# A change to a kernel

A Trainium2 kernel in raw Bass. Each change is traced through the code before it is run; then its result is given, and at the end why.

## The inputs

From the reference program:

~~~python
D_MODEL = 1024
BATCH = 1
SEQ = 512
DEPTH = 2
GRID_W = 64
CTX_LEN = 256
EPS = 1e-6
NEG_INF = -1e30
NA_HEADS = 8
NA_HEAD_DIM = 64
NA_WIDTH = NA_HEADS * NA_HEAD_DIM
NA_WIN_ROWS = 8
NA_WIN_COLS = 16
NA_COL_BLOCK = 16
NA_KEY_COLS = 32
SG_GROUPS = 4
SG_GROUP_DIM = 128
SG_WIDTH = SG_GROUPS * SG_GROUP_DIM
SG_CHUNK = 128
MLA_HEADS = 8
MLA_Q_RANK = 256
MLA_KV_RANK = 128
MLA_NOPE_DIM = 64
MLA_ROPE_DIM = 32
MLA_V_DIM = 64
MLA_QK_DIM = MLA_NOPE_DIM + MLA_ROPE_DIM
MLA_BLOCK = 128
ROPE_BASE = 10000.0
N_BRANCHES = 3
BRANCH_WIDTH = 512
PEER_HEADS = 8
PEER_KEYS = 128
PEER_EXPERTS = PEER_KEYS * PEER_KEYS
PEER_QUERY_DIM = 256
PEER_HALF = PEER_QUERY_DIM // 2
PEER_TOPK = 16
PEER_TOKEN_BLOCK = 128
IN_COLS = 3 * NA_WIDTH + MLA_Q_RANK + MLA_KV_RANK + MLA_ROPE_DIM + 2 * SG_WIDTH + N_BRANCHES * D_MODEL
kernel_name = "hybrid_na_sgmlp_mla_peer_diffusion_block"
~~~

The reference program's inputs, by name, type and shape:

~~~text
x: float32 [1, 512, 1024]
c: float32 [1, 1024]
ctx: float32 [1, 256, 1024]
c_ctx: float32 [1024]
w_mod: float32 [2, 1024, 6144]
b_mod: float32 [2, 6144]
g_norm1: float32 [2, 1024]
w_in: float32 [2, 1024, 6048]
na_g_q: float32 [2, 64]
na_g_k: float32 [2, 64]
na_rpb: float32 [2, 8, 15, 31]
sg_g: float32 [2, 512]
sg_w: float32 [2, 4, 128, 128]
sg_b: float32 [2, 4, 128]
mla_g_cq: float32 [2, 256]
mla_w_uq: float32 [2, 256, 768]
mla_g_ckv: float32 [2, 128]
mla_w_uk: float32 [2, 128, 512]
mla_w_uv: float32 [2, 128, 512]
mla_g_qn: float32 [2, 64]
mla_g_qr: float32 [2, 32]
mla_g_kn: float32 [2, 64]
mla_g_kr: float32 [2, 32]
w_branch: float32 [2, 3, 512, 1024]
w_out: float32 [2, 1024, 1024]
g_norm2: float32 [2, 1024]
peer_w_q: float32 [2, 1024, 2048]
peer_k1: float32 [2, 128, 128]
peer_k2: float32 [2, 128, 128]
peer_u: float32 [2, 16384, 1024]
peer_v: float32 [2, 16384, 1024]
~~~

## The kernel

This version passes the check below. Parts that the changes do not touch are left out, as marked.

~~~python
import concourse.bass as bass
from concourse import mybir
from contextlib import ExitStack
import numpy as np
P = 128
D, SEQ, CTX, LAYERS = 1024, 512, 256, 2
T = CTX + SEQ
N = 256
DK = D // P
EPS = 1e-6
GRID_W, ROWS = 64, SEQ // 64
HEADS, HD = 8, 64
NA_W = HEADS * HD
WIN_R, WIN_C = 8, 16
# ... lines 15 to 20 left out
C_U = C_KR + ROPE
C_SV = C_U + SG_W
C_GATE = C_SV + SG_W
PH, PK, TOPK, NEXP = 8, 128, 16, 128 * 128
# ... lines 25 to 31 stand in the diff
BG_STEP = 4.2
def constants():
    f = np.float32
    ident = np.eye(P, dtype=f)
    ones = np.full((P, P), 1.0 / D, f)
    rot = np.zeros((P, P), f)
# ... lines 38 to 40 left out
    t = np.arange(SEQ)
    nf = ROPE // 4
    inv = (np.float32(10000.0) ** (-np.arange(nf, dtype=f) / np.float32(nf))).astype(f)
    ang = np.concatenate([(t // GRID_W).astype(f)[:, None] * inv, (t % GRID_W).astype(f)[:, None] * inv], -1)
    cs = np.zeros((P, 2, SEQ), f)
# ... lines 46 to 52 stand in the diff
    half = np.zeros((P, 64), f)
    half[np.arange(P), np.arange(P) % 64] = 1.0
    sel = np.zeros((P, 4, 66), f)
    sel[:64, 0, 32] = sel[64:, 0, 33] = 1.0 / 64
    sel[:64, 1, 32] = 1.0 / 64
    sel[64:96, 1, 33] = 1.0 / 32
    sel[:, 2, 32] = 1.0 / KV_RANK
# ... lines 60 to 66 stand in the diff
    ALU, ACT, AX = mybir.AluOpType, mybir.ActivationFunctionType, mybir.AxisListType
    u_rows = peer_u.rearrange("l e d -> (l e) d")
    v_rows = peer_v.rearrange("l e d -> (l e) d")
    with ExitStack() as stack:
        def sb(name, shape, dt=F):
            return stack.enter_context(nc.sbuf_tensor(name, shape, dt))[tuple(slice(None) for _ in shape)]
        def sem(name):
            return stack.enter_context(nc.semaphore(name))
        X = sb("X", [P, DK, T])
        consts = sb("consts", [P, N_CONST])
        ident = consts[:, 0:P]
        ones = consts[:, P:2 * P]
        rot = consts[:, 2 * P:3 * P]
        o = 3 * P
# ... lines 81 to 90 stand in the diff
        modraw = [smalls[:, l, 0:48] for l in range(LAYERS)]
        gain_of = [smalls[:, l, 48:80] for l in range(LAYERS)]
        modcs = sb("modc", [P, LAYERS, 48, 2])
        modc_of = [modcs[:, l] for l in range(LAYERS)]
# ... lines 95 to 103 stand in the diff
        vals = sb("vals", [P, 2, 32])
        dots = sb("dots", [P, 2, TOPK])
        zarg = sb("zarg", [P, 2, TOPK])
        tanh = sb("tanh", [P, 2, TOPK])
        wgt = sb("wgt", [P, 2, TOPK])
        dg = sb("dg", [P, DG_RING, 64])
        kT = sb("kT", [P, 2, PK])
        scores = sb("scores", [P, 2, 16, PK])
        h2T = sb("h2T", [P, DK, N])
# ... lines 113 to 126 stand in the diff
        dig = sb("dig", [P, 2, 16], U32)
        digit = sb("digit", [P, 2, 16])
        expert = sb("expert", [P, 2, 16])
        gsum = sb("gsum", [P, 2])
# ... lines 131 to 134 left out
        def at(off, n):
            assert off + n <= R_LEN
            return region[:, off:off + n]
        def at3(off, a, n):
            return at(off, a * n).rearrange("p (a n) -> p a n", a=a)
        nakc, vnac = at3(0, 4, 256), at3(1024, 2, 512)
        nakl, vnal = at3(2048, 4, 512), at3(4096, 4, 512)
        ckvT, krT = at(6144, T), at(6912, T)
        aT = [at3(7680, 4, N), at3(7680, 4, N), at3(8704, 4, N)]
        hT_kq = at3(7680, DK, N)
        naq = [at3(9728, 4, N), at3(9728, 4, N), at3(10752, 4, N)]
# ... lines 146 to 159 stand in the diff
        sig, prod = at3(E, 3, N), at3(E + 768, 2, N)
        vg = at3(E + 1280, 2, 512)
        sgtmp = at3(E + 2304, 2, 512)
        bsb = at3(E + 3328, 4, P)
        qr = at3(E + 3840, 2, N)
# ... lines 165 to 178 left out
        nsq_ready = sem("nsq_ready")
        xn_ready = sem("xn_ready")
# ... lines 181 to 195 left out
        dve_chain = sem("dve_chain")
        act_chain = sem("act_chain")
        u_full = [sem(f"u_full{s}") for s in range(U_RING)]
        v_full = [sem(f"v_full{s}") for s in range(V_RING)]
# ... lines 200 to 211 left out
        misc_free = sem("misc_free")
# ... lines 213 to 217 left out
        loads, load_at, released = [], {}, {}
        def add_load(name, src):
            load_at[name] = len(loads)
# ... lines 221 to 227 stand in the diff
            bgs["front"] += 1
            plan.append(("topk", u, part) if part < 4 else ((("gnorm", u), ("relay", u), ("index", u))[part - 4]))
        def misc_clear():
            if bgs["front"] % 7 == 6:
# ... lines 232 to 238 stand in the diff
                if r == 0 and u % PH == 0:
                    misc_clear()
# ... lines 241 to 253 stand in the diff
                if r == 0:
                    plan.append(("wgt", u))
                plan.append(("diag", u, r))
                bgs["g"] += 1
            if bgs["a"] < bgs["d"] - lag:
                u, r = divmod(bgs["a"], PAIRS)
                plan.append(("sum", u, r))
                bgs["a"] += 1
                if r == 7 and u % PH == PH - 1:
                    misc_clear()
                    plan.append(("tail", u // PH))
                did = True
            return did
        def emit(step, cost=0.0):
            plan.append(step)
            owed[0] += cost
            while owed[0] >= BG_STEP:
                owed[0] -= BG_STEP
                if not bg_step():
                    owed[0] = 0.0
        def until_tail(tile):
# ... lines 275 to 282 stand in the diff
            emit(("fence", fences[0]))
        mods = []
        def some_mods(n):
            for _ in range(n):
                if mods:
                    l, c = mods.pop(0)
                    for hf in range(2):
                        add_load((l, "mod", c, hf), w_mod[l, c, hf])
                    emit(("modr", l, c), 1.2)
                    if c not in (0, 8):
                        emit(("modt", l, c - 1), 0.4)
                    if c in (7, 23):
                        emit(("modt", l, c), 0.4)
                        emit(("gains", l, 0 if c == 7 else 1))
        def item(key, raws, p0, p1, picks, row, spread, gains, dest, rope=None, load=None):
            return dict(key=key, raws=raws, p0=p0, p1=p1, pick=picks, row=row, spread=spread, gain=gains, dest=dest,
                        rope=rope, load=load)
        def run_batch(l, s, name, items, cost, between=None):
            for i, it in enumerate(items):
                if it["load"] is not None and it["load"][0] not in load_at:
                    add_load(*it["load"])
                emit(("raw", l, name, i), cost)
                if i:
                    emit(("stat", l, name, i - 1))
            emit(("stat", l, name, len(items) - 1))
            emit(("root", l, name))
            if between is not None:
                between()
            for i, it in enumerate(items):
                emit(("spread", l, name, i), 0.5)
                if i and items[i - 1]["rope"] is not None:
                    emit(("rope", l, name, i - 1), 0.4)
            if items[-1]["rope"] is not None:
# ... lines 316 to 321 stand in the diff
            emit(("h_wait", "kq"))
            loc = t0 - CTX
            kdst = nakc if s == 0 else nakl[:, :, loc:loc + N]
            items = []
            for what, g, dst, src in ((("q", G_Q, naq[s], w_q), ("k", G_K, kdst, w_k)) if queries else (("k", G_K, kdst, w_k),)):
                for ch in range(4):
                    r = len(items) * 2
                    items.append(item((l, s, what, ch), [("h", DK, P)], 0, P, [(SEL_64, 0, P)], r,
                                      [(0, 64, r), (64, P, r + 1)], [g], dst[:, ch, :],
                                      load=((l, s, what, ch), src[l, ch])))
            r = len(items) * 2
            items.append(item((l, s, "ckv"), [("h", DK, P)], 0, P, [(SEL_KV, 0, P)], r, [(0, P, r)], [G_CKV],
                              ckvT[:, t0:t0 + N], load=((l, s, "ckv"), w_ckv[l, 0])))
# ... lines 335 to 340 stand in the diff
                for c in range(4):
                    add_load((l, s, "v", c), w_v[l, c])
                emit(("values", l, s), 14.0)
                some_mods(4)
            run_batch(l, s, name, items, 3.9, values)
        def run_units(l, s, kind, units, cost, extra=None):
            n = len(units)
            for i in range(n + 3):
                if i < n:
                    if units[i]["bias"] is not None:
                        add_load(("bias", units[i]["bias"]), None)
                    emit(("score", l, s, kind, i), cost)
                if 1 <= i <= n:
                    emit(("scale", l, s, kind, i - 1))
                if 2 <= i < n + 2:
                    emit(("turn", l, s, kind, i - 2))
                if 3 <= i:
                    emit(("mixv", l, s, kind, i - 3))
                if extra is not None:
# ... lines 360 to 363 left out
        def na_stage(l, segments):
            units = []
            for s in segments:
                for t in (0, 1):
                    for h in range(HEADS):
                        p0, ch = 64 * (h % 2), h // 2
                        rows, cols = slice(p0, p0 + 64), slice(64 * h, 64 * h + 64)
                        un = dict(key=(l, s, "na", t, h), q=naq[s][rows, ch, t * P:(t + 1) * P], po=p0,
                                  dest=aT[s][rows, ch, t * P:(t + 1) * P], bias=None)
                        if s:
                            un["k"] = [(nakl[rows, ch, :], 512), (nakc[rows, ch, :], 256)]
                            un["v"] = [vnal[:, a, cols] for a in range(4)] + [vnac[:, a, cols] for a in range(2)]
                            un["bias"] = len(bias_order)
                            bias_order.append((fences[0], un["key"], na_bias[l, h, 2 * (s - 1) + t]))
                        else:
                            un["k"] = [(nakc[rows, ch, :], 256)]
                            un["v"] = [vnac[:, a, cols] for a in range(2)]
                        units.append(un)
# ... lines 382 to 399 stand in the diff
                items, r = [], 0
                for hh in range(4):
                    items.append(item((l, s, "mq", grp, hh), [("cq", 2, QK, hh * QK, 4 * QK)], 0, QK, [(SEL_QK, 0, QK)], r,
                                      [(0, 64, r), (64, 96, r + 1)], [G_QQ], qm[0:QK, hh, :],
                                      rope=qm[64:96, hh, :] if s else None, load=((l, s, "uq", grp), None)))
                    r += 2
                for hh in range(4):
                    for k0 in range(0, nk, N):
                        items.append(item((l, s, "mk", grp, hh, k0), [("ckv", k0, 64, hh * 64)], 0, 64, [(SEL_64, 0, 64)], r,
                                          [(0, 64, r)], [G_KN], km[0:64, hh, k0:k0 + N], load=((l, s, "uk", grp), None)))
                        r += 1
                assert r <= 32
                name = ("hd", s, grp)
                batches[(l, name)] = items
                def values(grp=grp):
                    for m in range(nk // N):
                        emit(("vm", l, s, grp, m), 1.0)
                run_batch(l, s, name, items, 1.4, values)
                units = []
                for t in (0, 1):
                    for hh in range(4):
# ... lines 421 to 423 left out
                        ks = [(km[0:QK, hh, 0:512], 512), (km[0:QK, hh, 512:768], 256)] if s else [(km[0:QK, hh, 0:N], N)]
                        units.append(dict(key=(l, s, "mla", t, h), q=qm[0:QK, hh, t * P:(t + 1) * P], po=p0, k=ks, bias=None,
                                          v=[vm[:, a, cols] for a in range(nk // P)],
                                          dest=mT[p0:p0 + 64, h // 2, t * P:(t + 1) * P]))
# ... lines 428 to 434 stand in the diff
                emit(("gu", l, s, ch), 3.5)
            for c in range(4):
                add_load((l, s, "sv", c), w_sv[l, c])
            emit(("gv", l, s), 14.0)
            for b in range(3):
                if b == 1:
                    add_load((l, s, "sgw"), sg_w[l])
                    bsb_no[(l, s)] = (len(bsb_no) + 1, fences[0])
                    for t in (0, 1):
                        emit(("mix", l, s, t), 1.6)
                    emit(("gated", l, s))
                for ch in range(8):
                    add_load((l, s, "gt", b, ch), w_gate[l, 8 * b + ch])
                    emit(("gt", l, s, b, ch), 3.5)
                    if ch % 2 == 0:
                        add_load((l, s, "wb", b, ch // 2), w_branch[l, b, ch // 2])
                    emit(("br", l, s, b, ch), 1.8)
                    if ch % 2:
                        some_mods(2)
            for ch in range(8):
# ... lines 455 to 462 stand in the diff
                if cc < 16:
                    add_load((l, s, "pq", cc), w_pq[l, cc])
# ... lines 465 to 472 stand in the diff
        for l in range(LAYERS):
            tile0 = 0 if l == 0 else 6
            if l:
# ... lines 476 to 486 left out
            for s in (A_S, B_S):
# ... lines 488 to 491 left out
            na_stage(l, (A_S, B_S))
            fence()
            for s in (A_S, B_S):
# ... lines 495 to 502 left out
        misc_no = {}
        block = stack.enter_context(nc.Block())
        def whole(eng, key):
            b, turn = jobs[key]
            eng.wait_ge(bank_full[b], turn + 1)
            return bank(b)
        def emptied(eng, key):
            b, turn = jobs[key]
            eng.wait_ge(bank_free[b], turn + 1)
        def frees(ins, key):
            ins.then_inc(bank_free[jobs[key][0]], 1)
# ... lines 514 to 525 left out
        def _(pe):
# ... lines 527 to 579 left out
            def misc_job(kind):
# ... lines 581 to 583 left out
                if m:
                    pe.wait_ge(misc_free, m)
# ... lines 586 to 588 left out
            for step in plan:
# ... lines 590 to 615 left out
                elif op == "norm":
# ... lines 617 to 619 left out
                    pe.wait_ge(nsq_ready, cnt["nsq"])
                    for k in range(DK):
                        ins = nc.tensor.matmul(bk[:, 0:N], ones, sqn[:, k, :], start=(k == 0), stop=(k == DK - 1))
                    fills(ins, key)
                elif op == "h_wait":
# ... lines 625 to 627 left out
                elif op == "raw":
                    _, l, name, i = step
                    items = batches[(l, name)]
                    it = items[i]
# ... lines 632 to 637 left out
                    w = weights(it["load"][0])
                    spec = it["raws"][0]
                    p0, p1 = it["p0"], it["p1"]
                    if spec[0] == "h":
                        for k in range(DK):
# ... lines 643 to 649 stand in the diff
                                                   start=(k == 0), stop=(k == 1))
                    else:
                        ins = nc.tensor.matmul(bk[p0:p1, 0:N], w[:, spec[3]:spec[3] + spec[2]], ckvT[:, spec[1]:spec[1] + N],
                                               start=True, stop=True)
                    fills(ins, key)
                    if it["key"][2] != "mk":
                        last_by_bank(it["load"][0], key)
                elif op == "stat":
                    _, l, name, i = step
                    items = batches[(l, name)]
                    it = items[i]
# ... lines 661 to 663 left out
                    off = 32 - it["row"]
                    ins = nc.tensor.matmul(bank(cnt["held"])[0:32, 0:N], sel_of[which][q0:q1, off:off + 32],
                                           sq[q0:q1, i % 3, :], start=(i == 0), stop=(i == len(items) - 1),
                                           skip_group_check=True)
                    if i == len(items) - 1:
                        fills(ins, (l, name, "stat"))
                        cnt["held"] = None
                elif op == "spread":
                    _, l, name, i = step
                    it = batches[(l, name)][i]
# ... lines 674 to 710 left out
                elif op == "score":
                    _, l, s, kind, i = step
# ... lines 713 to 719 left out
                elif op == "turn":
                    _, l, s, kind, i = step
# ... lines 722 to 733 left out
                elif op == "mixv":
                    _, l, s, kind, i = step
# ... lines 736 to 772 left out
                elif op == "out":
                    _, l, s, ch = step
                    if ch == 0:
                        cnt["mg"] += 1
                        pe.wait_ge(merged_done, cnt["mg"])
                    feature((l, s, "out", ch), (l, s, "wo", ch), merged)
                elif op == "pq":
                    _, l, s, cc = step
                    feature((l, s, "pq", cc), (l, s, "pq", cc), h2T)
                elif op == "sc":
                    _, l, s, cc = step
# ... lines 784 to 816 left out
                elif op == "sum":
                    _, u, r = step
                    p = PAIRS * u + r
                    tile = u // PH
                    first, last = p % (PAIRS * PH) == 0, p % (PAIRS * PH) == PAIRS * PH - 1
# ... lines 822 to 824 left out
                    for g in range(2):
                        n = 2 * p + g
                        pe.wait_ge(v_full[n % V_RING], 16 * (n // V_RING + 1))
                    for a in range(2):
                        for g in range(2):
                            n = 2 * p + g
                            ins = nc.tensor.matmul(bank(ACC[a])[64 * g:64 * g + 64, :], dg[:, n % DG_RING, :],
                                                   vb[:, n % V_RING, a * 512:(a + 1) * 512], start=first, stop=last,
                                                   tile_position=(0, 64 * g), skip_group_check=True)
                    ins.then_inc(v_used, 1)
                elif op == "tail":
                    tile = step[1]
                    pe.wait_ge(acc_copied, 2 * tile + 2)
                    for hf in range(2):
                        bk = misc_job(("tail", tile, hf))
                        for j in range(4):
                            ins = nc.tensor.transpose(bk[:, j * P:(j + 1) * P], tokout[:, 4 * hf + j, :], ident)
                        ins.then_inc(misc_full, 1)
        @block.scalar
# ... lines 844 to 850 stand in the diff
                ins.then_inc(act_chain, 1)
                act.wait_ge(act_chain, chain[0])
            act.wait_ge(c_in, 16)
            act.wait_ge(cs_zero, 1)
            link(nc.scalar.activation(cS[:, :, 0:2], cT[:, :, :], ACT.Sigmoid))
# ... lines 856 to 859 left out
            for step in plan:
                op = step[0]
                if op == "modr":
                    _, l, n = step
                    key = (l, "modr", n)
                    bk = whole(act, key)
                    if cnt["mod"] >= 2:
                        whole(act, mod_keys[-2])
                    frees(nc.scalar.activation(modrow[:, cnt["mod"] % 2, :], bk[:, 0:256], ACT.Copy), key)
                    emptied(act, key)
# ... lines 870 to 889 stand in the diff
                    dst, sh = hT_of[kind], 24 if w else 0
                    for k in range(DK):
                        cnt["xn"] += 1
                        act.wait_ge(xn_ready, cnt["xn"])
                        ins = nc.scalar.activation(dst[:, k, :], dst[:, k, :], ACT.Identity,
                                                   scale=gscale[:, l, w, strm, k:k + 1],
                                                   bias=modc_of[l][:, sh + k, strm:strm + 1])
                    ins.then_inc(h_ready, 1)
                elif op == "raw":
                    _, l, name, i = step
                    it = batches[(l, name)][i]
                    p0, p1, g = it["p0"], it["p1"], it["gain"][0]
                    key = it["key"] + ("raw",)
                    bk = whole(act, key)
                    nc.scalar.activation(sq[p0:p1, i % 3, :], bk[p0:p1, 0:N], ACT.Square).then_inc(sq_ready, 1)
                    frees(nc.scalar.activation(it["dest"], bk[p0:p1, 0:N], ACT.Copy, scale=gain_of[l][p0:p1, g:g + 1]), key)
                elif op == "root":
                    _, l, name = step
                    key = (l, name, "stat")
                    bk = whole(act, key)
                    if last_spread[0] is not None:
                        whole(act, last_spread[0])
                    last_spread[0] = batches[(l, name)][-1]["key"] + ("spread",)
                    frees(nc.scalar.activation(rs[0:32, :], bk[0:32, 0:N], ACT.Sqrt, bias=epsc[0:32, 0:1]), key)
                elif op == "values":
                    _, l, s = step
                    dst = vnac if s == 0 else vnal
# ... lines 917 to 929 left out
                elif op == "vm":
                    _, l, s, grp, m = step
                    vm = vm_l if s else vm_c
                    bk = whole(act, step)
                    frees(nc.scalar.activation(vm[:, 2 * m:2 * m + 2, :], bk.rearrange("p (a n) -> p a n", a=2), ACT.Copy), step)
                elif op == "score":
                    _, l, s, kind, i = step
# ... lines 937 to 943 left out
                    for a, (_, w) in enumerate(un["k"]):
                        dst = pr[:, i % 3, off:off + w]
# ... lines 946 to 953 left out
                elif op == "turn":
                    _, l, s, kind, i = step
# ... lines 956 to 965 left out
                elif op == "mixv":
                    _, l, s, kind, i = step
# ... lines 968 to 978 left out
                elif op == "gv":
# ... lines 980 to 986 left out
                    for t in range(2):
                        nc.scalar.activation(stats[:, t, 7:8], stats[:, t, 6:7], ACT.Sqrt, scale=1.0 / SG_W,
                                             bias=epsc[:, 0:1]).then_inc(sg_rt, 1)
# ... lines 990 to 999 left out
                elif op == "pq":
                    _, l, s, cc = step
# ... lines 1002 to 1008 left out
                elif op == "topk" and step[2] == 2:
                    u = step[1]
                    act.wait_ge(best_ready, u + 1)
                    if u >= 2:
                        act.wait_ge(misc_full, misc_no[("relay", u - 2)] + 1)
                    nc.scalar.activation(vals[:, u % 2, 16:32], best, ACT.Exp, bias=nbest,
                                         accum_out=gsum[:, u % 2:u % 2 + 1]).then_inc(gate_exp, 1)
                elif op == "head":
# ... lines 1017 to 1019 left out
                    for g in range(2):
                        for hf in range(2):
                            act.wait_ge(misc_full, misc_no[("head", tile, g, hf)] + 1)
                            nc.scalar.activation(h2cur[:, g, 512 * hf:512 * hf + 512], bank(MISC),
                                                 ACT.Copy).then_inc(misc_free, 1)
# ... lines 1025 to 1028 left out
                elif op == "diag":
# ... lines 1030 to 1033 left out
                    if p >= DG_RING // 2:
                        act.wait_ge(v_used, p - DG_RING // 2 + 1)
                    for g in range(2):
                        n = 2 * p + g
                        j = 2 * r + g
                        nc.scalar.activation(dg[:, n % DG_RING, :], half_id, ACT.Copy,
                                             scale=wgt[:, u % 2, j:j + 1]).then_inc(diag_ready, 1)
                elif op == "tail":
                    tile = step[1]
                    act.wait_ge(v_used, 64 * (tile + 1))
                    if last_tail[0] is not None:
                        act.wait_ge(misc_full, misc_no[("tail", last_tail[0], 1)] + 1)
                    last_tail[0] = tile
# ... lines 1047 to 1050 left out
        def _(dve):
            chain = [0]
            cnt = dict(sc=0, bias=0, sgt=0, sigs=0, gexp=0, kt=0)
            t_hist = []
            def link(ins):
                chain[0] += 1
                ins.then_inc(dve_chain, 1)
                dve.wait_ge(dve_chain, chain[0])
            def topk_part(u, part):
                l, t, h = unit_list[u]
                if part < 2:
                    x_ = scores[:, t % 2, 2 * h + part, :]
                    v_, i_ = topv[:, part, :], topi[:, part, :]
                    link(nc.vector.max(v_[:, 0:8], x_))
                    nc.vector.max_index(i_[:, 0:8], v_[:, 0:8], x_)
                    link(nc.vector.match_replace(wk, v_[:, 0:8], x_, NEG))
                    link(nc.vector.max(v_[:, 8:16], wk))
                    link(nc.vector.max_index(i_[:, 8:16], v_[:, 8:16], wk))
                elif part == 2:
                    c3 = cand.rearrange("p (k j) -> p k j", k=16)
                    nc.vector.tensor_copy(topif, topi[:, :, :])
                    link(nc.vector.tensor_tensor(c3, topv[:, 0, :].unsqueeze(2).broadcast_to([P, 16, 16]),
                                                 topv[:, 1, :].unsqueeze(1).broadcast_to([P, 16, 16]), ALU.add))
                    if u:
                        dve.wait_ge(gate_exp, u)
                    link(nc.vector.max(best[:, 0:8], cand))
                    nc.vector.max_index(pos[:, 0:8], best[:, 0:8], cand)
                    link(nc.vector.match_replace(cwk, best[:, 0:8], cand, NEG))
                    link(nc.vector.max(best[:, 8:16], cwk))
                    nc.vector.tensor_scalar(nbest, best[:, 0:1], -1.0, None, ALU.mult).then_inc(best_ready, 1)
                    link(nc.vector.max_index(pos[:, 8:16], best[:, 8:16], cwk))
                else:
                    nc.vector.tensor_single_scalar(dig[:, 0, :], pos[:, :], 4, ALU.logical_shift_right)
                    link(nc.vector.tensor_single_scalar(dig[:, 1, :], pos[:, :], 15, ALU.bitwise_and))
                    link(nc.vector.tensor_copy(digit, dig[:, :, :]))
                    for a in range(2):
                        link(nc.vector.tensor_tensor(oh, iota16, digit[:, a, :].unsqueeze(2).broadcast_to([P, 16, 16]),
                                                     ALU.is_equal))
                        link(nc.vector.tensor_tensor(oh, oh, topif[:, a, :].unsqueeze(1).broadcast_to([P, 16, 16]), ALU.mult))
                        link(nc.vector.tensor_reduce(expert[:, a, :], oh, axis=AX.X, op=ALU.add))
                    link(nc.vector.scalar_tensor_tensor(out=vals[:, u % 2, 0:16], in0=expert[:, 0, :], scalar=float(PK),
# ... lines 1092 to 1094 left out
            nc.vector.tensor_tensor(cS[:, :, 0:2], cS[:, :, 0:2], cT[:, :, :], ALU.mult).then_inc(c_done, 1)
            dve.wait_ge(small_in, 16)
            for l in range(LAYERS):
                for g, f in ((G_Q, 0.125), (G_QQ, float(QK) ** -0.5)):
                    link(nc.vector.tensor_scalar(gain_of[l][:, g:g + 1], gain_of[l][:, g:g + 1], f, None, ALU.mult))
            dve.wait_ge(const_in, 16)
            dve.wait_ge(x_in, 16 * 3)
            for step in plan:
                op = step[0]
                if op == "modt":
                    _, l, n = step
                    key = (l, "modt", n)
                    bk = whole(dve, key)
# ... lines 1108 to 1110 left out
                    frees(ins, key)
                    emptied(dve, key)
                elif op == "gains":
                    _, l, w = step
                    m, g = (4, G_N2) if w else (1, G_N1)
                    for strm in range(2):
                        link(nc.vector.scalar_tensor_tensor(out=gscale[:, l, w, strm, :], in0=modc_of[l][:, 8 * m:8 * m + 8, strm],
                                                            scalar=1.0, in1=gain_of[l][:, g:g + 8], op0=ALU.add, op1=ALU.mult))
# ... lines 1119 to 1130 stand in the diff
                    _, l, name = step
                    emptied(dve, (l, name, "stat"))
                    link(nc.vector.reciprocal(rs[0:32, :], rs[0:32, :]))
                    dve.sem_inc(rs_ready, 1)
                elif op == "spread":
                    _, l, name, i = step
                    it = batches[(l, name)][i]
                    key = it["key"] + ("spread",)
                    bk = whole(dve, key)
                    p0, p1 = it["p0"], it["p1"]
                    frees(nc.vector.tensor_tensor(it["dest"], it["dest"], bk[p0:p1, 0:N], ALU.mult), key)
                    if it["rope"] is not None:
                        emptied(dve, key)
                elif op == "rope":
                    _, l, name, i = step
                    it = batches[(l, name)][i]
                    key = it["key"] + ("rope",)
                    bk = whole(dve, key)
# ... lines 1149 to 1151 left out
                    frees(nc.vector.tensor_tensor(rtmp[64:96, :], bk[64:96, 0:N], sinT[64:96, c0:c0 + N], ALU.mult), key)
                    emptied(dve, key)
                    link(nc.vector.tensor_tensor(r, r, rtmp[64:96, :], ALU.add))
                    dve.sem_inc(rope_done, 1)
                elif op == "score":
                    _, l, s, kind, i = step
# ... lines 1158 to 1182 left out
                elif op == "scale":
                    _, l, s, kind, i = step
# ... lines 1185 to 1215 left out
                elif op == "br":
# ... lines 1217 to 1219 left out
                    emptied(dve, (l, s, "gt", b, ch))
                    key = (l, s, "br", b, ch)
                    bk = whole(dve, key)
                    dst = merged[:, ch, :] if b == 0 else prod[:, n % 2, :]
                    frees(nc.vector.scalar_tensor_tensor(out=dst, in0=sig[:, n % 3, :], scalar=1.0, in1=bk[:, 0:N], op0=ALU.add,
                                                         op1=ALU.mult), key)
                    if b:
                        emptied(dve, key)
                        m = merged[:, ch, :]
                        ins = nc.vector.tensor_tensor(m, m, dst, ALU.add)
                        if b == 2 and ch == 7:
                            ins.then_inc(merged_done, 1)
                elif op == "out":
                    _, l, s, ch = step
                    key = (l, s, "out", ch)
                    bk = whole(dve, key)
                    strm = 1 if s == 0 else 0
                    xx = X[:, ch, N * s:N * s + N]
                    frees(nc.vector.scalar_tensor_tensor(out=xx, in0=bk[:, 0:N], scalar=modc_of[l][:, 16 + ch, strm:strm + 1],
                                                         in1=xx, op0=ALU.mult, op1=ALU.add), key)
                elif op == "sc":
                    _, l, s, cc = step
                    key = (l, s, "sc", cc)
                    bk = whole(dve, key)
                    frees(nc.vector.tensor_copy(scores[:, :, cc, :], bk[:, 0:2 * PK].rearrange("p (t k) -> p t k", t=2)), key)
                elif op == "sc_end":
                    emptied(dve, (step[1], step[2], "sc", 15))
                elif op == "fence":
                    fence_wait(dve, step[1])
                elif op == "turn":
                    _, l, s, kind, i = step
                    if i == 0:
                        t_hist.clear()
                    t_hist.append(units_of[(l, s, kind)][i]["key"])
                elif op == "topk":
                    topk_part(step[1], step[2])
                elif op == "gnorm":
                    u = step[1]
                    dve.wait_ge(gate_exp, u + 1)
                    link(nc.vector.reciprocal(grcp, gsum[:, u % 2:u % 2 + 1]))
                    nc.vector.tensor_scalar(vals[:, u % 2, 16:32], vals[:, u % 2, 16:32], grcp, None,
                                            ALU.mult).then_inc(vals_ready, 1)
                elif op == "index":
                    u = step[1]
                    l = unit_list[u][0]
                    m = misc_no[("relay", u)]
                    dve.wait_ge(misc_full, m + 1)
                    if u >= IDX_RING:
                        dve.wait_ge(v_used, PAIRS * (u - IDX_RING + 1))
                    src = bank(MISC)[:, 0:32].rearrange("p (g q c) -> p g q c", g=2, q=2)
                    nc.vector.tensor_scalar(idx[:, u % IDX_RING, :].rearrange("p (c g) -> p g c", g=2), src[:, :, 0, :],
                                            float(l * NEXP), None, ALU.add).then_inc(idx_ready, 1)
                    nc.vector.tensor_copy(gate[:, u % IDX_RING, :].rearrange("p (c g) -> p g c", g=2),
                                          src[:, :, 1, :]).then_inc(misc_free, 1)
                elif op == "dots":
                    _, u, r = step
                    if r == 0 and u % PH == 0:
                        dve.wait_ge(misc_free, misc_no[("head", u // PH, 1, 1)] + 1)
                    for g in range(2):
                        j = 2 * r + g
                        n = TOPK * u + j
                        dve.wait_ge(u_full[n % U_RING], 16 * (n // U_RING + 1))
# ... lines 1282 to 1291 left out
                elif op == "wgt":
# ... lines 1293 to 1295 left out
                    if u >= 2:
                        dve.wait_ge(v_used, PAIRS * (u - 1))
# ... lines 1298 to 1301 left out
                elif op == "tail":
# ... lines 1303 to 1305 left out
                    for hf in range(2):
                        dve.wait_ge(misc_full, misc_no[("tail", tile, hf)] + 1)
# ... lines 1308 to 1313 left out
                        ins.then_inc(misc_free, 1)
        @block.gpsimd
        def _(pool):
            pool.memset(epsc[:, :], EPS).then_inc(eps_ready, 1)
            pool.memset(cS[:, :, :], 0.0).then_inc(cs_zero, 1)
            for step in plan:
                op = step[0]
                if op == "dots":
# ... lines 1322 to 1324 left out
                    for g in range(2):
                        j = 2 * r + g
                        n = TOPK * u + j
                        if n >= U_RING:
                            pool.wait_ge(u_used, n - U_RING + 1)
                        pool.indirect_dma_start(ub[:, n % U_RING, :], None, u_rows,
                                                bass.IndirectOffsetOnAxis(ap=idx[:, u % IDX_RING, j:j + 1], axis=0)
                                                ).then_inc(u_full[n % U_RING], 16)
                elif op == "sum":
# ... lines 1334 to 1337 left out
                    for g in range(2):
                        j = 2 * r + g
                        n = TOPK * u + j
                        pool.indirect_dma_start(vb[:, n % V_RING, :], None, v_rows,
                                                bass.IndirectOffsetOnAxis(ap=idx[:, u % IDX_RING, j:j + 1], axis=0)
                                                ).then_inc(v_full[n % V_RING], 16)
        @block.sync
        def _(sp):
            sp.dma_start(consts[:, :], const).then_inc(const_in, 16)
            sp.dma_start(cT[:, :, :], cond).then_inc(c_in, 16)
            sp.dma_start(smalls[:, :, :], columns).then_inc(small_in, 16)
            sp.dma_start(X[:, :, 0:CTX], ctx_in).then_inc(x_in, 16)
            sp.dma_start(X[:, :, CTX:CTX + N], x[:, :, 0:N]).then_inc(x_in, 16)
            sp.dma_start(X[:, :, CTX + N:T], x[:, :, N:SEQ]).then_inc(x_in, 16)
            kt_done = 0
            for name, src in loads:
                if name[0] == "bias":
# ... lines 1355 to 1361 left out
                    sp.dma_start(bias[:, nb % 2, :], rows).then_inc(bias_in[nb % 2], 16)
# ... lines 1363 to 1378 left out
            for s in (A_S, B_S):
                sp.wait_ge(misc_free, misc_no[("tail", 6 + 2 * (s - 1) + 1, 1)] + 1)
                sp.dma_start(out[:, :, N * (s - 1):N * s], X[:, :, N * s:N * (s + 1)]).then_inc(out_in, 16)
# ... lines 1382 to 1390 left out
def bias_layout(rpb):
    pad = np.pad(np.asarray(rpb), ((0, 0), (0, 0), (0, 0), (0, 1)), constant_values=-1e30)
    q, k = np.arange(SEQ), np.arange(SEQ)
    row = (k // GRID_W)[None, :] - (q // GRID_W)[:, None] + WIN_R - 1
# ... lines 1395 to 1411 left out
def kernel(**inputs):
# ... lines 1413 to 1418 left out
    def feed(name, a):
        a = _np.ascontiguousarray(a)
        arrays[name] = a
        args.append(nc.dram_tensor(name, a.shape, _mybir.dt.from_np(a.dtype), kind="ExternalInput").ap())
# ... lines 1423 to 1456 left out
    args.append(nc.dram_tensor("out_0_dram", (P, D // P, SEQ), _mybir.dt.float32, kind="ExternalOutput").ap())
# ... lines 1458 to 1461 left out
~~~

## The check

Each version is built for the chip and then run in the instruction-level simulator with its race detector on. The run must end, and the outputs must be finite and agree with the reference within bounds. A version can fail by a data race, a semaphore race, a deadlock, NaN or inf, wrong values, a read of memory that it has not written, or a refusal by the build. The simulator fills memory that was never written with NaN and refuses most reads of bytes that still belong to an earlier tile.

## Change 1, to the kernel above

~~~diff
--- before.py
+++ after.py
@@ -25,7 +25,7 @@
 NEG = -3.0e38
 GELU_C = 0.7978845608028654
 W_SLOTS, W_LEN = 5, 1024
-U_RING, V_RING, IDX_RING, DG_RING = 6, 4, 8, 8
+U_RING, V_RING, IDX_RING, DG_RING = 6, 4, 24, 8
 DIAG_LEAD, SUM_LAG = 2, 11
 PAIRS = 8
 CTX_S, A_S, B_S = 0, 1, 2
@@ -46,7 +46,7 @@
     for a in (64, 80):
         cs[a:a + 16, 0] = np.cos(ang).T
         cs[a:a + 16, 1] = np.sin(ang).T
-    iota = np.tile(np.arange(16, dtype=f)[None, None, :], (P, 16, 1))
+    iota = np.tile(np.arange(16, dtype=f)[None, :], (P, 1))
     fold = np.zeros((P, 2), f)
     for g in range(4):
         fold[32 * g, 0] = fold[32 * g + 1, 1] = 1.0
@@ -60,7 +60,7 @@
     sel[:, 3, 32] = 1.0 / Q_RANK
     return np.concatenate([ident, ones, rot, cs.reshape(P, -1), iota.reshape(P, -1), fold, half,
                            sel.reshape(P, -1)], axis=1)
-N_CONST = 3 * P + 2 * SEQ + 256 + 2 + 64 + 4 * 66
+N_CONST = 3 * P + 2 * SEQ + 16 + 2 + 64 + 4 * 66
 def program(nc, x, ctx_in, na_bias, sg_w, sg_b, peer_u, peer_v, w_mod, w_q, w_k, w_v, w_cq, w_ckv, w_kr, w_uq, w_uk,
             w_u, w_sv, w_gate, w_branch, w_out, w_pq, peer_k, cond, columns, const, out):
     F, U32 = mybir.dt.float32, mybir.dt.uint32
@@ -81,10 +81,10 @@
         cosT = consts[:, o:o + SEQ]
         sinT = consts[:, o + SEQ:o + 2 * SEQ]
         o += 2 * SEQ
-        iota16 = consts[:, o:o + 256].rearrange("p (k j) -> p k j", k=16)
-        fold = consts[:, o + 256:o + 258]
-        half_id = consts[:, o + 258:o + 322]
-        o += 322
+        iota16 = consts[:, o:o + 16].unsqueeze(1).broadcast_to([P, 16, 16])
+        fold = consts[:, o + 16:o + 18]
+        half_id = consts[:, o + 18:o + 82]
+        o += 82
         sel_of = [consts[:, o + 66 * m:o + 66 * m + 66] for m in range(4)]
         SEL_64, SEL_QK, SEL_KV, SEL_CQ = range(4)
         smalls = sb("smalls", [P, LAYERS, 80])
@@ -95,9 +95,8 @@
         G_N1, G_N2, G_Q, G_K, G_SG, G_CQ, G_CKV, G_QQ, G_KN, G_KR = 0, 8, 16, 17, 18, 22, 24, 25, 26, 27
         gscale = sb("gscale", [P, LAYERS, 2, 2, DK])
         epsc = sb("epsc", [P, 1])
-        cT = sb("cT", [P, DK, 2])
-        modrow = sb("modrow", [P, 2, 256])
-        cS = sb("cS", [P, DK, 32])
+        rn_keep = sb("rn_keep", [P, 2, N])
+        cq_keep = sb("cq_keep", [P, 2, N])
         stats = sb("stats", [P, 4, 8])
         idx = sb("idx", [P, IDX_RING, TOPK], U32)
         gate = sb("gate", [P, IDX_RING, TOPK])
@@ -113,14 +112,16 @@
         h2cur = sb("h2cur", [P, 2, D])
         ub = sb("ub", [P, U_RING, D])
         vb = sb("vb", [P, V_RING, D])
+        modrow = vb[:, 0, 0:512].rearrange("p (a n) -> p a n", a=2)
+        cS = vb[:, 0, 512:768].rearrange("p (k n) -> p k n", k=DK)
+        cT = vb[:, 0, 768:784].rearrange("p (k n) -> p k n", k=DK)
         tokout = sb("tokout", [P, DK, P])
-        wk = sb("wk", [P, PK])
         topv = sb("topv", [P, 2, 16])
         topi = sb("topi", [P, 2, 16], U32)
         topif = sb("topif", [P, 2, 16])
         cand = sb("cand", [P, 256])
         cwk = sb("cwk", [P, 256])
-        oh = sb("oh", [P, 16, 16])
+        wk, oh = cwk[:, 0:PK], cwk.rearrange("p (k j) -> p k j", k=16)
         best = sb("best", [P, 16])
         nbest = sb("nbest", [P, 1])
         pos = sb("pos", [P, 16], U32)
@@ -146,14 +147,15 @@
         hT_mla = at3(9728, DK, N)
         mT, uT = at3(9728, 4, N), at3(10752, 4, N)
         hT_mg, merged = at3(2048, DK, N), at3(4096, DK, N)
-        km_l, vm_l, qm_l, cqT_l = at3(0, 4, T), at3(3072, 6, 256), at3(4608, 4, N), at3(5632, 2, N)
-        km_c, vm_c, qm_c, cqT_c = at3(2048, 4, N), at3(3072, 2, 256), at3(4608, 4, N), at3(5632, 2, N)
+        km_l, vm_l, qm_l, cqT_b = at3(0, 4, T), at3(3072, 6, 256), at3(4608, 4, N), at3(5632, 2, N)
+        km_c, vm_c, qm_c = at3(2048, 4, N), at3(3072, 2, 256), at3(4608, 4, N)
         E = 11776
         bias = at3(E, 2, 512)
         pr = at3(E + 1024, 3, 768)
         ptr = at3(E + 3328, 2, 768)
         sqn = at3(E, DK, N)
-        rn_kq, rn_mg = at(E + 2048, N), at(E + 4352, N)
+        rn_mg = at(E + 4352, N)
+        rn_of = [rn_keep[:, 0, :], rn_keep[:, 0, :], rn_keep[:, 1, :]]
         sq = at3(E + 2304, 3, N)
         rs = at(E + 3072, N)
         rtmp = at(E + 3328, N)
@@ -221,7 +223,7 @@
             loads.append((name, src))
         plan = []
         owed = [0.0]
-        bgs = dict(avail=0, front=0, d=0, g=0, a=0)
+        bgs = dict(avail=0, front=0, d=0, g=0, a=0, rate=1)
         TILES = [(0, 0), (0, 1), (0, 2), (0, 3), (0, 4), (0, 5), (1, 2), (1, 3), (1, 4), (1, 5)]
         def topk_step():
             u, part = divmod(bgs["front"], 7)
@@ -232,7 +234,7 @@
                 topk_step()
         def bg_step():
             did = False
-            if bgs["d"] < PAIRS * PH * bgs["avail"] and bgs["d"] - bgs["a"] < SUM_LAG + 2:
+            if bgs["d"] < PAIRS * bgs["avail"] and bgs["d"] - bgs["a"] < SUM_LAG + 2:
                 u, r = divmod(bgs["d"], PAIRS)
                 while bgs["front"] < 7 * (u + 1):
                     topk_step()
@@ -241,13 +243,13 @@
                     plan.append(("head", u // PH))
                 plan.append(("dots", u, r))
                 bgs["d"] += 1
-                for _ in range(2 if bgs["front"] < 7 * (u + 2) + r else 1):
-                    if bgs["front"] < min(7 * (u + 3), 7 * PH * bgs["avail"]):
+                for _ in range(2 if bgs["front"] < 7 * (u + 2) + r else bgs["rate"]):
+                    if bgs["front"] < min(7 * (u + 2 + 8 * bgs["rate"]), 7 * bgs["avail"]):
                         topk_step()
                 if r == 7:
                     plan.append(("gelu", u))
                 did = True
-            more = bgs["d"] < PAIRS * PH * bgs["avail"]
+            more = bgs["d"] < PAIRS * bgs["avail"]
             lag = SUM_LAG if more else 0
             while bgs["g"] < min(bgs["a"] + DIAG_LEAD + 1, bgs["d"] - (lag - DIAG_LEAD if more else 0)):
                 u, r = divmod(bgs["g"], PAIRS)
@@ -275,8 +277,10 @@
             while bgs["a"] < PAIRS * PH * (tile + 1):
                 bg_step()
         def until_front(tile):
-            while bgs["front"] < 7 * PH * (tile + 1) or bgs["d"] <= PAIRS * PH * tile:
+            while bgs["d"] <= PAIRS * PH * tile:
                 bg_step()
+            while bgs["front"] < 7 * PH * (tile + 1):
+                topk_step()
         fences = [0]
         def fence():
             fences[0] += 1
@@ -316,6 +320,9 @@
                 emit(("rope", l, name, len(items) - 1), 0.4)
             emit(("batch_end", l, name))
         batches = {}
+        def cq_items(l, s, dst, row):
+            return [item((l, s, "cq", a), [("h", DK, P)], 0, P, [(SEL_CQ, 0, P)], row, [(0, P, row)], [G_CQ + a],
+                         dst[:, a, :], load=((l, s, "cq", a), w_cq[l, a])) for a in range(2)]
         def kq_stage(l, s, queries):
             t0 = N * s
             emit(("norm", l, s, "kq"), 6.0)
@@ -335,6 +342,8 @@
             items.append(item((l, s, "kr"), [("h", DK, ROPE)], 64, 96, [(SEL_QK, 64, 96)], r, [(64, 96, r + 1)], [G_KR],
                               krT[64:96, t0:t0 + N], rope=krT[64:96, t0:t0 + N] if s else None,
                               load=((l, s, "kr"), w_kr[l, 0])))
+            if queries and s != B_S:
+                items.extend(cq_items(l, s, cq_keep, 20))
             name = ("kq", s)
             batches[(l, name)] = items
             def values():
@@ -382,18 +391,15 @@
             units_of[(l, segments[0], "na")] = units
             run_units(l, segments[0], "na", units, 5.4 if segments[0] else 2.6, lambda i: some_mods(1))
         def mla_stage(l, s):
-            km, vm, qm, cqT = (km_l, vm_l, qm_l, cqT_l) if s else (km_c, vm_c, qm_c, cqT_c)
+            km, vm, qm = (km_l, vm_l, qm_l) if s else (km_c, vm_c, qm_c)
             t0, nk = N * s, (T if s else N)
-            emit(("norm", l, s, "mla"), 6.0)
             emit(("kr_rows", l, s))
-            emit(("h_wait", "mla"))
-            items = []
-            for a in range(2):
-                items.append(item((l, s, "cq", a), [("h", DK, P)], 0, P, [(SEL_CQ, 0, P)], 0, [(0, P, 0)], [G_CQ + a],
-                                  cqT[:, a, :], load=((l, s, "cq", a), w_cq[l, a])))
-            name = ("cq", s)
-            batches[(l, name)] = items
-            run_batch(l, s, name, items, 3.9)
+            if s == B_S:
+                emit(("renorm", l, s, "mla"), 0.5)
+                emit(("h_wait", "mla"))
+                name = ("cq", s)
+                batches[(l, name)] = cq_items(l, s, cqT_b, 0)
+                run_batch(l, s, name, batches[(l, name)], 3.9)
             for grp in range(2):
                 add_load((l, s, "uq", grp), w_uq[l, grp])
                 add_load((l, s, "uk", grp), w_uk[l, grp])
@@ -428,7 +434,8 @@
                 units_of[(l, s, ("mla", grp))] = units
                 run_units(l, s, ("mla", grp), units, 5.4 if s else 2.6, lambda i: some_mods(1) if i % 2 else None)
         def merge_stage(l, s):
-            emit(("norm", l, s, "mg"), 6.0)
+            bgs["rate"] = 2
+            emit(("renorm", l, s, "mg"), 0.5)
             emit(("h_wait", "mg"))
             for ch in range(4):
                 add_load((l, s, "u", ch), w_u[l, ch])
@@ -455,8 +462,10 @@
                 add_load((l, s, "wo", ch), w_out[l, ch])
                 emit(("out", l, s, ch), 3.5)
         def query_stage(l, s):
+            assert not mods or l or s
             if bgs["avail"]:
-                until_front(bgs["avail"] - 1)
+                until_front(bgs["avail"] // PH - 1)
+            bgs["rate"] = 1
             emit(("norm", l, s, "n2"), 6.0)
             emit(("h_wait", "n2"))
             for cc in range(17):
@@ -465,8 +474,10 @@
                     emit(("pq", l, s, cc), 3.5)
                 if cc:
                     emit(("sc", l, s, cc - 1), 0.8)
+                if cc and cc % 2 == 0:
+                    bgs["avail"] += 1
+            bgs["avail"] += PH
             emit(("sc_end", l, s))
-            bgs["avail"] += 2
         mods.extend((0, c) for c in range(8))
         some_mods(8)
         mods.extend((l, c) for l in range(LAYERS) for c in range(24) if l or c >= 8)
@@ -643,7 +654,7 @@
                             ins = nc.tensor.matmul(bk[p0:p1, 0:N], w[:, k * spec[2]:(k + 1) * spec[2]], h_src[0][:, k, :],
                                                    start=(k == 0), stop=(k == DK - 1))
                     elif spec[0] == "cq":
-                        cq = cqT_l if name[1] else cqT_c
+                        cq = cqT_b if name[1] == B_S else cq_keep
                         for k in range(2):
                             wo = k * spec[4] + spec[3]
                             ins = nc.tensor.matmul(bk[p0:p1, 0:N], w[:, wo:wo + spec[2]], cq[:, k, :],
@@ -844,7 +855,7 @@
         def _(act):
             chain = [0]
             cnt = dict(mod=0, xn=0, neg=0, sgt=0, sgv=0, sigs=0, gs=0)
-            last_spread, last_norm, last_tail, out_key = [None], [None], [None], [None]
+            last_spread, last_tail = [None], [None]
             t_hist, o_hist, sig_hist, mod_keys = [], [], [], []
             def link(ins):
                 chain[0] += 1
@@ -870,20 +881,18 @@
                     act.sem_inc(modrow_ready, 1)
                     mod_keys.append((l, "modt", n))
                     cnt["mod"] += 1
-                elif op == "norm":
+                elif op in ("norm", "renorm"):
                     _, l, s, kind = step
                     t0 = N * s
-                    rn = rn_mg if kind in ("mg", "n2") else rn_kq
-                    if kind == "n2":
-                        emptied(act, (l, s, "out", 7))
-                    elif kind == "kq" and l:
-                        act.wait_ge(misc_free, misc_no[("tail", 2 * s + 1, 1)] + 1)
-                    if last_norm[0] is not None:
-                        act.wait_ge(xn_ready, cnt["xn"])
-                    nc.scalar.activation(sqn, X[:, :, t0:t0 + N], ACT.Square).then_inc(nsq_ready, 1)
-                    last_norm[0] = step
-                    bk = whole(act, step)
-                    frees(nc.scalar.activation(rn, bk[:, 0:N], ACT.Sqrt, bias=epsc[:, 0:1]), step)
+                    if op == "norm":
+                        if kind == "n2":
+                            emptied(act, (l, s, "out", 7))
+                        elif l:
+                            act.wait_ge(misc_free, misc_no[("tail", 2 * s + 1, 1)] + 1)
+                        nc.scalar.activation(sqn, X[:, :, t0:t0 + N], ACT.Square).then_inc(nsq_ready, 1)
+                        bk = whole(act, step)
+                        frees(nc.scalar.activation(rn_mg if kind == "n2" else rn_of[s], bk[:, 0:N], ACT.Sqrt,
+                                                   bias=epsc[:, 0:1]), step)
                     w = 1 if kind == "n2" else 0
                     act.wait_ge(gs_done, 2 * l + w + 1)
                     strm = 1 if s == 0 else 0
@@ -1119,12 +1128,13 @@
                     if w:
                         link(nc.vector.tensor_scalar(modc_of[l][:, 16:24, :], modc_of[l][:, 16:24, :], 0.5, None, ALU.mult))
                     dve.sem_inc(gs_done, 1)
-                elif op == "norm":
+                elif op in ("norm", "renorm"):
                     _, l, s, kind = step
                     t0 = N * s
-                    rn = rn_mg if kind in ("mg", "n2") else rn_kq
-                    emptied(dve, step)
-                    link(nc.vector.reciprocal(rn, rn))
+                    rn = rn_mg if kind == "n2" else rn_of[s]
+                    if op == "norm":
+                        emptied(dve, step)
+                        link(nc.vector.reciprocal(rn, rn))
                     for k in range(DK):
                         nc.vector.tensor_tensor(hT_of[kind][:, k, :], X[:, k, t0:t0 + N], rn, ALU.mult).then_inc(xn_ready, 1)
                 elif op == "root":
~~~

### Trace

1. The hunks in order.
 - `IDX_RING` 8→24: `idx`, `gate`.
 - `iota` shrinks from 256 to 16 columns; `N_CONST`, `iota16`, `fold`, `half_id` offsets follow.
 - `cT`, `modrow`, `cS` lose their own tensors and become views of `vb[:, 0, :]`; `rn_keep`, `cq_keep` are new.
 - `wk`, `oh` become views of `cwk`.
 - `cqT_l/cqT_c` become `cqT_b`; `rn_kq` becomes `rn_of`.
 - `bgs` gains `rate`; `avail` counts units, not tiles; `until_front` changes.
 - `cq_items` joins the "kq" batch (row 20) for CTX and A; `mla_stage` keeps a "cq" batch for B only.
 - "renorm" replaces the mg norm and, for B, the mla norm.
 - `query_stage` raises `avail` inside its cc loop and no longer after "sc_end".
 - PE picks `cq_keep` or `cqT_b`; ACT and DVE norm branches are rewritten, and `last_norm` with its wait is gone.

2. Constants. Old offset step: 256+2+64 = 322. New: 16+2+64 = 82. `iota16` is [P,16] with a zero-step middle dim, so [p,k,j] = j as before. It is a VectorE SBUF input with partitions in dim 0, which is legal. Closed.

3. `vb` slot 0. `modrow` is columns 0:512, `cS` 512:768 (8×32), `cT` 768:784 (8×2), disjoint and inside 1024. Can the first V gather (n=0) overwrite them while they are live?
 - Mods emitted before the first query: kq gives 4; CTX na up to 19 trips; merge gives 3×4×2 = 24. After the first eight, 40 remain; 4+19+24 already exceeds 40 (the call of `extra` is left out), and `assert not mods or l or s` stands there.
 - Each DVE "modt" waits `whole(dve, key)`, so PE has read `modrow`, and PE's "modr" read of `cS` came before ACT's copy. The idx used by the gather is written by DVE later, in `index`. The pool's `idx_ready` wait is in left-out lines. With it, the chain is complete.

4. `wk`/`oh` on `cwk`. Part 0 and part 1 write `wk` by a linked `match_replace`, then linked readers. Part 2 writes `cwk` and ends with a linked `max_index` reading it. Part 3 writes `oh` after that link; each use is linked. The next unit writes `wk` after the linked reduce. Closed.

5. Index ring. With rate 2, front is capped at `7 * (u + 18)`. The sums trail the dots by at most `SUM_LAG + 2` = 13 pairs, below two units. `index` waits `v_used >= PAIRS * (u - 23)`. A front 17 units ahead plus two of lag is under 24, so the wait is for sums already in the plan. No cycle from this.

6. Norms. Was the removed `act.wait_ge(xn_ready, cnt["xn"])` needed? ACT still waits for each k inside the loop, with cnt rising by one, and "renorm" runs the same loop on both engines: eight increments, eight waits. The last k's wait covers all. `rn_keep` row 0 is shared by CTX and A, and ACT has passed those waits before it rewrites it. Closed on the count.

7. "renorm" on DVE drops `emptied(dve, step)`, which also placed DVE after PE's earlier work. The DVE write of `hT_mg` (2048:4096) lies over `km`/`vm`. DVE does call `fence_wait(dve, step[1])` at fences. The stage sequence (495–502) and `fence_wait` itself are left out, so this stays undecided and carries no weight.

8. cq rows. q and k use rows 0–15, ckv 16, kr up to 19, both cq items row 20, within the 32 stat rows. `cq_keep` holds one segment: CTX, then A; B uses `cqT_b`. No collision appears in the printed lines.

9. Space: removed 240+16+512+256+128+256 floats = 5632 bytes; added 4096 for the keep buffers and 2048 for the rings. Growth is 512 bytes; no total can be formed.

10. `avail` inside the cc loop. At cc=2 the plan has `("sc", …, 0)` and `("sc", …, 1)`, so unit 0 (head 0, columns 0 and 1) has its copies issued. At cc=16 all of head 7's are issued; the odd tile follows with `bgs["avail"] += PH`. So data are issued in order. Are they also complete?
 The writer is `frees(nc.vector.tensor_copy(scores[:, :, cc, :], …), key)`, which bumps `bank_free` with no DVE wait. The reader is `link(nc.vector.max(v_[:, 0:8], x_))` with x_ = `scores[:, t % 2, 2 * h + part, :]`. The wait between them was "sc_end": `emptied(dve, (step[1], step[2], "sc", 15))`, before any `avail` rise. It now comes later than the first rises.

11. First query by hand, `avail` = 0 (no background work, so `owed` is reset to 0 each time it fires):
 - norm 6.0 fires: owed 0.
 - pq0: 3.5. pq1: 7.0 fires, 0.
 - sc0: 0.8. pq2: 4.3 fires, 0.
 - sc1: 0.8. Then `avail` = 1.
 - pq3: 4.3 ≥ 4.2; `bg_step` sees d = 0 < 8 and front = 0 < 7, so it appends `("topk", 0, 0)`.

 DVE's stream is: wait bank_full for sc0, copy to scores[:, :, 0, :]; wait bank_full for sc1, copy to scores[:, :, 1, :]; nothing for pq3 (no such branch stands between "out" and "sc"); then max on scores[:, 0, 0, :]. No wait on either copy's completion stands between.

12. Could another semaphore order it? DVE's only wait after copy sc0 is `whole` for sc1. It proves copy sc0 done only if PE had waited for sc0's bank to be freed before filling sc1, that is, if sc1 or the intervening pq2 took that bank. The bank assignment is left out; a rotation of three or more banks gives no such proof. ACT's "pq" evacuation concerns PE's query jobs and the `qr` buffers; its left-out lines show no printed use of sc0's bank.
 Part 1 is different: the links inside part 0 wait for a later DVE instruction, so copy sc1 is then covered.

13. Is queue order enough? The Trainium skill, on VectorE, states that the drain does not make a same-engine read-after-write safe and that a semaphore is needed; it also notes that one intervening DVE op removed the stale read on the chip in the measured case. Here copy sc1 does intervene, so a stale value is unlikely, but nothing orders the pair, and that is what a race detector judges. The kernel's other VectorE chains printed here use `link` or `emptied` for the same need: rope after spread, `m` after `dst`, and the former sc_end.

14. Later trips: at each next even cc a new unit opens. Its topk follows linked DVE work of earlier units, if that comes after the copy, so some are covered. In the first query the first unit is not.

15. Weighing: aliases, constants, ring depth and xn counts close; the fence question is open on unseen lines. The early `avail` rise takes topk ahead of the only wait that completed the score copies, and the hand run reaches it deterministically at cc=3 of the first query. The forecast is a detected race on `scores` between `tensor_copy` and `max` on VectorE. The remaining doubt is the unseen bank assignment.

Verdict before the run: it fails with a data race (chance of passing: 17 in 100).

### Result

The version failed with a data race.

~~~text
RaceCondition: Single-core race (core 0)
READ(scores) without proper synchronization with prior op WRITE(scores) which is DVE instruction #327, but this READ is only synchronized with DVE instructions through #326.
Prior Instruction I-22903 : DVE TensorCopy wait:S[bank_full5]>=63 out=[dt.float32@scores_set:[[4096, 128], [2048, 2], [1, 128]]] in=[dt.float32@banks_set+2560:[[4096, 128], [1, 256]]]  update:S[bank_free5]++1
Current Instruction I-22906 : DVE Max out=[dt.float32@topv_set:[[32, 128], [1, 8]]] in=[dt.float32@scores_set:[[4096, 128], [1, 128]]]  update:S[dve_chain]++1
~~~

## Trying a fix

Steps 10 to 13 found it. The prior write, DVE #327 (I-22903, a TensorCopy that frees bank 5), fills column 0 of `scores`. Max I-22906 reads that column while synchronized only through #326. The completion wait must stand before each `avail` rise, and "sc_end" comes after the first ones.

~~~diff
--- before.py
+++ after.py
@@ -1253,4 +1253,6 @@
                     bk = whole(dve, key)
                     frees(nc.vector.tensor_copy(scores[:, :, cc, :], bk[:, 0:2 * PK].rearrange("p (t k) -> p t k", t=2)), key)
+                    if cc % 2:
+                        emptied(dve, key)
                 elif op == "sc_end":
                     emptied(dve, (step[1], step[2], "sc", 15))
~~~

`avail` rises only after an odd "sc" step, so every topk of that head follows the new wait. As with the old wait on copy 15, completion of the odd copy covers the even one before it. The wait needs only DVE's own increment, adds no count and no space, and cannot close a cycle. What remains is a hidden second fault, chiefly the renorm writes to `hT_mg` or `hT_mla` without `emptied`, which depend on unseen fences. Chance of passing: 80 in 100.

The patched version passed the check.

The run confirms that `emptied(dve, key)` after odd copies cures the reported race; the patched version was not run on a chip. The early `avail` rises stay. VectorE now waits for each odd copy before later work, and "sc_end" repeats the wait on copy 15. "The completion wait must stand before each `avail` rise" is too strong: a wait before each first read would also order it.

## Why change 1 failed

A VectorE read needs a wait or an explicit drain that proves its producer complete, even when both instructions stand in the same queue. The simulator's message applies this rule, and the Trainium skill on VectorE agrees. Before the change, `avail` rose after "sc_end", and that wait protected the same lines.

That page also reports that one intervening VectorE op removed the stale read in the measured case. Copy 1 stands between here, so harm on a chip is unclear.

The trace in hindsight. Steps 10 and 11 decided it, and step 12 excluded the other orderings on the printed lines. One detail needs correcting: step 8 puts kr at rows up to 19, but `r` is not raised after the ckv item, so it stays 16 and kr takes row 17; row 20 is free all the same. Recounted: 4.3 against 4.2, eight rises of `avail` in the loop plus `PH`, 17 units ahead plus less than two under 24, and 6144 − 5632 = 512 bytes all hold.

The message settles step 12's doubt: the unseen bank assignment gave no order. Step 3 rested on the unseen `idx_ready` wait and the unseen call of `extra`, steps 6 and 8 on the unseen stage order for `rn_keep` and `cq_keep`, and step 7 on the unseen `fence_wait`. The patched version keeps all of these, so its pass closes them for the simulator only. That the failing query is the first one is likely; offset 0 fits it, but the message names neither layer nor segment.

To carry over. When a change lets consumer work be planned before the stage's closing wait, find for each first read the wait that proves its own producer complete, on the same VectorE queue too.
